# A conditioned transformer layer: FFN, two-branch sequence mixer, FFN

A Trainium2 kernel in Tile, and a series of changes to it. Each change is traced through the code, then its result is given.

The kernel runs one layer over 256 tokens of width 2048 in three stages, each with its own pools: a gated FFN, a mixer and a second gated FFN. `wtile` brings the matrix weights in through `nc.sync` DMAs and splits them into high and low parts, so that each `prod` on the Tensor engine is three matmuls accumulated in PSUM. Shift, scale and gate vectors come from `w_adaT`: `ada_jobs` makes a list of jobs, each multiplying one block (half a block in the mixer) by `scb` on the Vector engine and summing it into `acc`, and `fin` then adds the biases held in `bgt`. `finish` drains the remaining jobs, normalises the stage's output rows and adds them to `x`. The framework derives semaphore waits from the order in which the code reads and writes each tile, and it gives slots per tag.

## The inputs

The reference program's inputs, by name, type and shape:

~~~text
x: float32 [1, 256, 2048]
c: float32 [1, 2048]
w_ada: float32 [1, 2048, 18432]
b_ada: float32 [1, 18432]
ffn1_pre_g: float32 [1, 2048]
ffn1_post_g: float32 [1, 2048]
ffn1_w_gate: float32 [1, 2048, 5632]
ffn1_w_up: float32 [1, 2048, 5632]
ffn1_w_down: float32 [1, 5632, 2048]
mix_pre_g: float32 [1, 2048]
mix_post_g: float32 [1, 2048]
w_in: float32 [1, 2048, 7184]
gdn_conv_w: float32 [1, 4, 3072]
gdn_a_log: float32 [1, 8]
gdn_dt_bias: float32 [1, 8]
gdn_norm_g: float32 [1, 128]
w_out: float32 [1, 2048, 2048]
ffn2_pre_g: float32 [1, 2048]
ffn2_post_g: float32 [1, 2048]
ffn2_w_gate: float32 [1, 2048, 5632]
ffn2_w_up: float32 [1, 2048, 5632]
ffn2_w_down: float32 [1, 5632, 2048]
~~~

## The kernel

This version passes the check below. Parts that the changes do not touch are left out, as marked.

~~~python
from contextlib import ExitStack, nullcontext
import numpy as np
import concourse.bass as bass
import concourse.bacc as bacc
import concourse.tile as tile
from concourse import bass_utils, mybir
F32 = mybir.dt.float32
F32R = mybir.dt.float32r
I32 = mybir.dt.int32
BF16 = mybir.dt.bfloat16
AF = mybir.ActivationFunctionType
ALU = mybir.AluOpType
AX = mybir.AxisListType
PSUM = bass.MemoryType.PSUM
P = 128
SEQ = 256
NT = SEQ // P
D = 2048
KC = D // P
NF = 5632 // 512
PARTS = (range(0, 4), range(4, 8), range(8, NF))
W2 = 2 * P
EPS = 1e-6
SCALE = 128.0 ** -0.5
NEG = -1e30
MAGIC1 = float(0x5F3759DF)
MAGIC = float(0x5F3759DF - (3 << 23) - (1 << 31))
LEAD = 14
STEPS = ((0, 2), (2, 5), (5, 8), (8, 12), (12, 16))
DRAIN, EARLY = 2, 1
FILL1, FILL2, FILL3 = 0.52, 0.78, 0.2
RB, WB = 4, 4
NB4, NB2 = 7, 12
WARM = 18
APART = 2
OFF = 16
LAG_G, LAG_ROWS, LAG_SUMS = 6, 2, 4
BANKS6 = ["acc"] * 4 + ["mix"] * 2
LEVELS = (2, 4, 8, 16, 32, 64)
C_Z, C_AB, C_MQ, C_MK, C_MV = 3072, 4096, 4112, 5136, 6160
def constants():
    i = np.arange(P)
    f = np.float32
    c = {}
    c["ident"] = np.eye(P)
    c["ones"] = np.ones((P, P))
    c["tri"] = (i[:, None] <= i[None, :])
    c["emask"] = np.where(i[:, None] <= i[None, :], 0.0, NEG)
    c["m1"] = ((i[None, :] % 2 == 1) & (i[:, None] == i[None, :] - 1))
    for s in LEVELS:
        c[f"m{s}"] = ((i[:, None] // s) % 2 == 1) & (i[None, :] // s == i[:, None] // s - 1)
    sm = np.where(i[None, :] <= i[:, None], 0.0, NEG)
    c["smask"] = np.concatenate([sm, np.zeros((P, P)), sm], axis=1)
    inv = 500000.0 ** (-np.arange(0, 32, 2, dtype=np.float32) / np.float32(32))
    ang = np.arange(SEQ, dtype=np.float32)[:, None] * inv.astype(np.float32)[None, :]
    for n, v in (("cos", np.cos(ang)), ("sin", np.sin(ang))):
        c[n] = v.reshape(NT, P, 16).transpose(1, 0, 2).reshape(P, NT * 16)
    off, cols = {}, ([], [])
    for k, v in c.items():
        m = k[0] == "m" or k in ("emask", "smask")
        off[k] = (m, sum(w.shape[1] for w in cols[m]), v.shape[1])
        cols[m].append(v.astype(f))
    full, masks = (np.ascontiguousarray(np.concatenate(w, axis=1)) for w in cols)
    return full, masks.astype(mybir.dt.np(BF16)), off
CONST, MASKS, COFF = constants()
NC = CONST.shape[1]
class Layer:
    def __init__(self, nc, tc, dr):
        self.nc, self.tc, self.dr = nc, tc, dr
        self.jobs, self.credit = [], 0.0
        self.queues = ([], [], [])
        self.done = {}
    def step(self):
        for q in self.queues:
            while q:
                if next(q[0], True):
                    q.pop(0)
                    continue
                break
    def steps_left(self):
        while any(self.queues):
            self.step()
    def split(self, src, hi, lo):
        self.nc.scalar.copy(hi, src)
        self.nc.vector.tensor_tensor(lo, src, hi.bitcast(F32), op=ALU.subtract)
    def wtile(self, src):
        rows, cols = src.shape
        n, h = rows // P, 1024 // cols
        out = []
        for k in range(0, n, h):
            m = min(h, n - k)
            t = self.rawp.tile([P, h, cols], F32, name="raw", tag="raw")[:, :m]
            self.nc.sync.dma_start(t, src[k * P:(k + m) * P].rearrange("(c p) n -> p c n", p=P))
            hi = self.wp.tile([P, h, cols], F32R, name="whi", tag="whi")[:, :m]
            lo = self.wp.tile([P, h, cols], F32R, name="wlo", tag="wlo")[:, :m]
# ... lines 96 to 99 left out
    def prod(self, out, a, b, first, last):
        mm = self.nc.tensor.matmul
        mm(out, a[0], b[0], start=first, stop=False)
        mm(out, a[0], b[1], start=False, stop=False)
        return mm(out, a[1], b[0], start=False, stop=last)
    def unit(self, acc, rows, src, col, stat, pair=False):
        rows = list(rows)
        groups = [[r] for r in rows[:-2]] + ([rows[-2:]] if pair else [[r] for r in rows[-2:]])
        for g in groups:
            ws = [self.wtile(src[r * 512:(r + 1) * 512, col:col + 512]) for r in g]
            for t in range(NT):
                s = slice(t * P, (t + 1) * P)
                for r, w in zip(g, ws):
                    for c in range(4):
                        hi, lo = stat(r * 4 + c)
                        self.mm = self.prod(acc[t], (hi[:, s], lo[:, s]), w(c), r == rows[0] and c == 0,
                                            r == rows[-1] and c == 3)
                self.step()
    def bank(self, kind, shape):
        b = self.banks[kind]
        b.append(b.pop(0))
        return self.psum.tile(shape, F32, name=kind, tag=b[-1], bufs=4 if b[-1] == "acc" else 2)
    def new_acc(self, tag=None):
        if tag:
            self.banks["acc"] = [tag] * 2
        return [self.bank("acc", [P, 512]) for _ in range(NT)]
    def h_at(self, k):
        return self.hT[k // 4][0][:, k % 4], self.hT[k // 4][1][:, k % 4]
    def fill(self):
        if self.jobs:
            self.credit += self.rate
            while self.credit >= 1 and self.jobs:
                self.credit -= 1
                self.jobs.pop(0)()
    def after(self, eng):
        done = self.done.pop(eng, None)
        return self.tc.issue_after(done.ins) if done else nullcontext()
    def drain(self):
        while self.jobs:
            self.jobs.pop(0)()
    def ada_piece(self, acc, v, k, h):
        w = self.adap.tile([P, self.aw], F32, name="ada", tag="ada")
        r, cols = (v * KC + k) * P, slice(h * self.aw, (h + 1) * self.aw)
        self.nc.sync.dma_start(w, self.dr["w_adaT"][r:r + P, cols])
        with self.after("dve"):
            self.nc.vector.scalar_tensor_tensor(w, w, 1.0, self.scb[:, cols], op0=ALU.mult, op1=ALU.mult,
                                                accum_out=acc[:, h, k:k + 1])
    def ada_jobs(self, v, ks, fin):
        st, parts = {}, D // self.aw
        def job(k, h):
            def go():
                if (k, h) == (ks[0], 0):
                    st["acc"] = self.sm.tile([P, parts, KC], F32, name="am", tag="am", bufs=1)
                self.ada_piece(st["acc"], v, k, h)
                if (k, h) == (ks[-1], parts - 1):
                    fin(v, slice(ks[0], ks[-1] + 1), st["acc"])
            return go
        return [job(k, h) for k in ks for h in range(parts)]
    def k(self, name):
        m, o, n = COFF[name]
        if m:
            return self.masks[:, o:o + n]
        return self.cst[:, o:o + n] if o < W2 else self.mcst[:, o - W2:o - W2 + n]
    def fin(self, v, ks, acc):
        i, m = v // 3, v % 3
        out = (self.sh, self.d, self.gc)[m][i][:, ks]
        at = lambda n: self.bgt[:, n * KC + ks.start:n * KC + ks.stop]
        w = self.nc.vector
        w.tensor_tensor(out, acc[:, 0, ks], at(v), op=ALU.add)
        if acc.shape[1] == 2:
            w.tensor_tensor(out, out, acc[:, 1, ks], op=ALU.add)
        if m == 1:
            w.scalar_tensor_tensor(out, out, 1.0, at(9 + i), op0=ALU.add, op1=ALU.mult)
        if m == 2:
            w.scalar_tensor_tensor(out, out, 1.0 if i == 1 else 0.5, at(12 + i), op0=ALU.mult, op1=ALU.mult)
    def gate_rows(self, i, n):
        nc = self.nc
        G = self.tmp.tile([P, 512], F32, name="G", **self.gtag)
        def stages():
            dg = self.tmp.tile([P, 4, P], F32, name="dg", **self.junk)
            for c in range(4):
                k = n * 4 + c
                nc.vector.tensor_scalar(dg[:, c], self.k("ident"), self.gc[i][:, k:k + 1], None, op0=ALU.mult)
            for _ in range(LAG_ROWS):
                yield
            ps = self.bank("ms", [P, 4, P])
            for c in range(4):
                nc.tensor.matmul(ps[:, c], self.k("ones"), dg[:, c], start=True, stop=True)
            nc.scalar.copy(G, ps.rearrange("p c n -> p (c n)"))
            yield
        self.queues[2].append(stages())
        return G
    def spread_c(self):
        nc = self.nc
        one = self.tmp.tile([1, P], F32, name="one", **self.junk)
        nc.vector.memset(one, 1.0)
        for h in range(2):
            row = self.tmp.tile([1, D // 2], F32, name="row", tag="t4", bufs=2)
            nc.sync.dma_start(row, self.dr["c"][:, h * D // 2:(h + 1) * D // 2])
            for n in range(2):
                ps = self.bank("acc", [P, 512])
                nc.tensor.matmul(ps, one, row[:, n * 512:(n + 1) * 512], start=True, stop=True)
                o = h * D // 2 + n * 512
                nc.scalar.activation(self.scb[:, o:o + 512], ps, AF.Silu)
    def rsqrt(self, out, t, tag):
        v = self.nc.vector
        u = self.sm.tile(list(t.shape), F32, name="rq_u", tag=tag)
        v.tensor_scalar(out.bitcast(I32), t.bitcast(I32), 1, None, op0=ALU.logical_shift_right)
        v.tensor_scalar(out.bitcast(I32), out.bitcast(I32), -1.0, MAGIC, op0=ALU.mult, op1=ALU.add)
        for a2 in (64.0, 16.0, 4.0):
            v.scalar_tensor_tensor(u, out, a2, out, op0=ALU.mult, op1=ALU.mult)
            v.tensor_tensor(u, u, t, op=ALU.mult)
            last = v.scalar_tensor_tensor(out, u, 3.0, out, op0=ALU.subtract, op1=ALU.mult)
        return last
    def rsqrt1(self, out, t, tag):
        v = self.nc.vector
        u, tq = (self.sm.tile([P, 1], F32, name="rq_" + n, tag=tag + n) for n in "uq")
        v.tensor_scalar(out.bitcast(I32), t.bitcast(I32), 1, None, op0=ALU.logical_shift_right)
        v.tensor_scalar(out.bitcast(I32), out.bitcast(I32), -1.0, MAGIC1, op0=ALU.mult, op1=ALU.add)
        v.tensor_scalar(tq, t, -2.0 ** -13, None, op0=ALU.mult)
        for sc, c in ((t, 3.0), (t, 12.0), (tq, -3.0 / 32)):
            v.scalar_tensor_tensor(u, out, sc, out, op0=ALU.mult, op1=ALU.mult)
            last = v.scalar_tensor_tensor(out, u, c, out, op0=ALU.subtract, op1=ALU.mult)
        return last
    def rstd(self, parts, n, tag):
        s, r = (self.sm.tile([P, NT], F32, name=tag + m, tag=tag + m) for m in "sr")
        self.nc.vector.tensor_reduce(s, parts, axis=AX.X, op=ALU.add)
        self.nc.vector.tensor_scalar(s, s, 1.0 / n, EPS, op0=ALU.mult, op1=ALU.add)
        for t in range(NT):
            self.rsqrt1(r[:, t:t + 1], s[:, t:t + 1], tag)
        return r
    def new_h(self):
        self.hT = [[self.hp.tile([P, 4, SEQ], F32R, name=f"h{p}{g}", tag=f"h{p}{g}") for p in "hl"]
                   for g in range(4)]
    def diag(self, dg, t, s, eng=None):
        if eng:
            return eng.activation(dg[:, t], self.k("ident"), AF.Copy, scale=s[:, t:t + 1])
        return self.nc.vector.tensor_scalar(dg[:, t], self.k("ident"), s[:, t:t + 1], None, op0=ALU.mult)
    def warm(self):
        h = self.hT[3][0]
        with self.tc.issue_after(self.mm.ins):
            ps = self.bank("ms", [P, 512])
            for n in range(WARM):
                self.nc.tensor.matmul(ps, h[:, 0, :P], h[:, 0:2], start=True, stop=True)
    def make_h(self, i, terms, ks, ts=range(NT)):
        nc = self.nc
        s = slice(ts[0] * P, (ts[-1] + 1) * P)
        for j in range(ks[0] // 2, ks[-1] // 2 + 1):
            kk = [k for k in ks if k // 2 == j]
            m = len(kk)
            full = self.tmp.tile([P, 2, SEQ], F32, name="hfull", **self.junk)
            ps = self.bank("ms", [P, 2, SEQ])
            for e, k in enumerate(kk):
                for t in ts:
                    out = ps[:, e, t * P:(t + 1) * P]
                    if len(terms[0]) == 1:
                        nc.tensor.transpose(out, terms[0][0](t, k), self.k("ident"))
                        continue
                    for n, (src, dg) in enumerate(terms):
                        nc.tensor.matmul(out, src(t, k), dg[:, t], start=n == 0, stop=n == len(terms) - 1)
            for e, k in enumerate(kk):
                act = nc.scalar.activation(full[:, e, s], ps[:, e, s], AF.Identity, bias=self.sh[i][:, k:k + 1],
                                           scale=self.d[i][:, k:k + 1])
# ... lines 263 to 266 left out
    def square_sum(self, src, acc):
        junk = self.tmp.tile([P, 512], F32, name="junk", **self.junk)
        self.nc.scalar.activation(junk, src, AF.Square, accum_out=acc)
    def stats(self):
        return self.sm.tile([P, 4, NT, 4], F32, name="stats", tag="stats")
    def x_squares(self, st):
        for n in range(4):
            for t in range(NT):
                self.square_sum(self.x[:, t, n * 512:(n + 1) * 512], st[:, 3, t, n:n + 1])
                yield
    def y_block(self, n, t, y, src, st, G, nxt):
        v = self.nc.vector
        self.square_sum(src, st[:, 0, t, n:n + 1])
        if not nxt and n == 3:
            self.G3 = G
            return
        v.tensor_tensor(y, src, G, op=ALU.mult)
        if nxt:
            junk = self.tmp.tile([P, 512], F32, name="junk", **self.junk)
            v.scalar_tensor_tensor(junk, y, 2.0, self.x[:, t, n * 512:(n + 1) * 512], op0=ALU.mult, op1=ALU.mult,
                                   accum_out=st[:, 1, t, n:n + 1])
            self.square_sum(y, st[:, 2, t, n:n + 1])
    def finish(self, i, ys, st, first=None):
        self.drain()
        self.steps_left()
        nc = self.nc
        v = nc.vector
        x = lambda n, t: self.x[:, t, n * 512:(n + 1) * 512]
        def add(n, t):
            return v.scalar_tensor_tensor(x(n, t), ys[n][:, t], r[:, t:t + 1], x(n, t), op0=ALU.mult, op1=ALU.add)
        if first is None:
            r = self.sm.tile([P, NT], F32, name="ry", tag="ry")
            for t in range(NT):
                rt = r[:, t:t + 1]
                a = self.sm.tile([P, 1], F32, name="ra", tag="ra")
                v.tensor_reduce(a, st[:, 0, t], axis=AX.X, op=ALU.add)
                v.tensor_scalar(a, a, 1.0 / D, EPS, op0=ALU.mult, op1=ALU.add)
                self.rsqrt1(rt, a, "ra")
                for n in range(4):
                    if n == 3:
                        nc.gpsimd.tensor_tensor(ys[n][:, t], ys[n][:, t], self.G3, op=ALU.mult)
                    if t == 0 and n > 1:
                        u = self.tmp.tile([P, 512], F32, name="ry", tag="t4", bufs=2)
                        nc.scalar.activation(u, ys[n][:, t], AF.Copy, scale=rt)
                        nc.gpsimd.tensor_tensor(x(n, t), x(n, t), u, op=ALU.add)
                    else:
                        with self.tc.issue_after(self.tail.ins) if n == 1 and t == 0 else nullcontext():
                            add(n, t)
                    nc.sync.dma_start(self.dr["out"][t * P:(t + 1) * P, n * 512:(n + 1) * 512], x(n, t))
            return
        r, r2, rr = (self.sm.tile([P, NT], F32, name=m, tag=m) for m in ("fr", "fr2", "frr"))
        dg = self.tmp.tile([P, 2, NT, P], F32, name="dg", **self.junk)
        for t in range(NT):
            su, b = (self.sm.tile([P, 4], F32, name=m, tag=m) for m in ("su", "sb"))
            a = self.sm.tile([P, 1], F32, name="fa", tag="fa")
# ... lines 322 to 335 left out
        xk = cut(lambda t, k: x(k // 4, t)), dg[:, 0]
        yk = cut(lambda t, k: ys[k // 4][:, t]), dg[:, 1]
        xs = {}
        xsk = cut(lambda t, k: xs[t]),
# ... lines 340 to 344 left out
        def held(*after):
            st = ExitStack()
            for i in after:
                st.enter_context(self.tc.issue_after(i.ins))
            return st
        def chunk(k, ts):
            n = k // 4
            if n and k % 4 == 0:
                with held(ends[k - 5][1]):
                    for t in range(NT):
                        add(n, t)
                        xs[t] = self.tmp.tile([P, 512], F32, name="xs", **self.gtag)
                        nc.scalar.activation(xs[t], x(n, t), AF.Copy, scale=r2[:, t:t + 1])
            with held(*mms[-1:]):
                ends[k] = self.make_h(i + 1, (xsk,) if n else (xk, yk), (k,), ts)
        def weights(p):
            with held(*ends[p * 2 - 1] if 0 < p < 4 else ()):
                w[p] = self.wtile(src[p * W2:(p + 1) * W2, col:col + 512])
        def products(k, ts):
            hi, lo = self.h_at(k)
            for t in ts:
                s = slice(t * P, (t + 1) * P)
                mm = self.prod(acc[t], (hi[:, s], lo[:, s]), w[k // 2](k % 2), k == 0, k == KC - 1)
            mms.append(mm)
        todo = [(k, (t,)) for t in range(NT) for k in range(APART)] + [(k, range(NT)) for k in range(APART, KC)]
        for m in range(len(todo) + 2):
            if m < len(todo):
# ... lines 372 to 375 left out
            if m > 1:
                products(*todo[m - 2])
        dve = ends[KC - 1][1]
        with self.tc.issue_after(dve.ins):
            for t in range(NT):
                self.done["dve"] = add(0, t)
        return acc
    def ffn(self, i, wg, wu, wd, start=None, first=None):
# ... lines 384 to 387 left out
        def product(u, acc, place=None):
            m, n = u
            if m == "g":
                gT[n] = sl = place or self.tmp.tile([P, NT, 512], F32, name="silu", tag="t4", bufs=2)
                for t in range(NT):
                    nc.scalar.activation(sl[:, t], acc[t], AF.Silu)
                return
            sl = gT[n]
            for t in range(NT):
                nc.vector.tensor_tensor(sl[:, t], sl[:, t], acc[t], op=ALU.mult)
        def turn(n):
            sl, pss = gT[n], []
            for j in range(2):
                ps = self.bank("ms", [P, 2, SEQ])
                for e in range(2):
                    for t in range(NT):
                        c = j * 2 + e
                        nc.tensor.transpose(ps[:, e, t * P:(t + 1) * P], sl[:, t, c * P:(c + 1) * P], self.k("ident"))
                pss.append(ps)
            hi = self.gp.tile([P, 4, SEQ], F32R, name="ghi", tag="ghi")
            lo = self.gp.tile([P, 4, SEQ], F32R, name="glo", tag="glo")
            for j, ps in enumerate(pss):
                jj = slice(j * 2, j * 2 + 2)
                self.split(ps, hi[:, jj], lo[:, jj])
            gT[n] = (hi, lo)
        ys = [None] * 4
        st = self.stats()
        lead = self.lead(units[:LEAD], src, start, product, turn) if start else ()
        for nth, blocks in enumerate(PARTS):
# ... lines 417 to 432 left out
            for n in range(4):
                acc = self.new_acc()
                if last:
                    G = self.gate_rows(i, n)
                self.unit(acc, range(len(blocks)), wd[base * 512:], n * 512, stat, last and n == 3)
                if nth == 0:
                    ys[n] = self.tmp.tile([P, NT, 512], F32, name=f"y{n}", tag=f"y{n}")
                for t in range(NT):
                    y = ys[n][:, t]
                    if nth == 0:
                        nc.scalar.copy(y, acc[t])
                        continue
                    to = y if not last or i == n - 1 == 2 else self.tmp.tile([P, 512], F32, name="ysum", **self.junk)
# ... lines 446 to 449 left out
    def lead(self, units, src, start, product, turn):
# ... lines 451 to 453 left out
        for n, u in enumerate(units[2:]):
            pool, tag = (self.gp, "glo" if n % 2 else "ghi") if n < 8 else (self.tmp, f"y{n - 8}")
            part[u] = pool.tile([P, NT, 512], F32, name="part", tag=tag)
# ... lines 457 to 492 left out
    def tok_unit(self, col):
        acc = self.new_acc()
        self.unit(acc, range(4), self.dr["w_in"], col, self.h_at)
        return acc
    def conv_unit(self, which, half):
        nc = self.nc
        pre = self.tmp.tile([P, 4, SEQ], F32, name="qkv"[which] + "T", tag="b4", bufs=NB4)
# ... lines 500 to 515 left out
    def norm_sums(self, t, ss):
        nc = self.nc
        sq = self.tmp.tile([P, 4, SEQ], F32, name="sq", tag="b4", bufs=NB4)
# ... lines 519 to 528 left out
    def gates(self):
        nc = self.nc
        v = nc.vector
        one = lambda shp, n: self.yp.tile(shp, F32, name=n)
        S = [P, NT, 8]
        self.beta, g, G, t, e, p = (one(S, n) for n in ("beta", "g", "G", "gt", "ge", "gp_"))
        w = self.tmp.tile([P, KC, 16], F32, name="wab", tag="b2", bufs=NB2)
# ... lines 536 to 538 left out
        ab = self.tmp.tile([P, KC, 32], F32R, name="ab", tag="b2", bufs=NB2)
# ... lines 540 to 547 left out
        r = self.tmp.tile([P, SEQ], F32, name="abT", tag="b2", bufs=NB2)[0:32]
# ... lines 549 to 588 left out
    def z_unit(self, half, z, acc=None):
        nc = self.nc
        acc = acc or self.tok_unit(C_Z + half * 512)
        for t in range(NT):
            nc.scalar.activation(z[:, t].rearrange("p h d -> p (h d)"), acc[t], AF.Silu)
            nc.vector.tensor_tensor(z[:, t], z[:, t], self.ng[:, None, :].to_broadcast([P, 4, P]), op=ALU.mult)
    def gdn(self, half, qT, kT, vT, ssq, ssk, o):
# ... lines 596 to 600 left out
        sm = lambda n, shp=(P, NT, 4): self.sm.tile(list(shp), F32, name=n, tag=n)
        b2 = lambda n: self.tmp.tile(B4, F32, name=n, tag="b2", bufs=NB2)
# ... lines 603 to 606 left out
        def each(lhs, rhs):
            ps = ms()
            for p in range(4):
                mm(ps[:, p], lhs(p), rhs(p), start=True, stop=True)
            return ps
        def flip(src):
            ps = ms()
            for p in range(4):
                nc.tensor.transpose(ps[:, p], src(p), ident)
            return ps
        at = lambda t: lambda p: t[:, p]
        E, L, T, M, X = ([b2(n) for _ in range(NT)] for n in ("E", "L", "T", "M", "X"))
# ... lines 619 to 665 left out
        nc.scalar.copy(kt, flip(lambda p: kT[:, p, tok[0]]))
        v.tensor_tensor(w0, each(at(T[0]), at(vd[0])), bc(B[:, 0]), op=ALU.mult)
        yield
        ps = each(at(E[0]), at(w0))
        v.tensor_copy(o[:, 0], ps)
        v.tensor_tensor(w0, w0, bc(kd), op=ALU.mult)
        yield
        S = b2("S")
        nc.scalar.copy(S, each(at(kt), at(w0)))
        yield
        R, Q = b2("R"), b2("Q")
        v.tensor_tensor(R, each(lambda p: kT[:, p, tok[1]], at(S)), bc(self.eG[:, hs]), op=ALU.mult)
        v.tensor_tensor(R, vd[1], R, op=ALU.subtract)
        v.tensor_tensor(Q, each(lambda p: qT[:, p, tok[1]], at(S)), bc(self.eG[:, hs]), op=ALU.mult)
        yield
        w1 = b2("w1")
        v.tensor_tensor(w1, each(at(T[1]), at(R)), bc(B[:, 1]), op=ALU.mult)
        yield
        v.tensor_tensor(o[:, 1], each(at(E[1]), at(w1)), Q, op=ALU.add)
        yield
        ss, f = sm("oss"), sm("of")
        for u in range(NT):
            sq = b2("osq")
# ... lines 689 to 700 left out
    def kb(self, name):
        return self.k(name)[:, None, :].to_broadcast([P, 4, P])
    def gdn_gate(self, half, o, z):
# ... lines 704 to 708 left out
        for u in range(NT):
            ps = self.bank("ms", [P, 4, P])
            for p in range(4):
                nc.tensor.transpose(ps[:, p], o[:, u, p], self.k("ident"))
            s = slice(u * P, (u + 1) * P)
            self.split(ps, hi[:, :, s], lo[:, :, s])
        yield
    def rope_unit(self, col, name):
# ... lines 717 to 719 left out
        r = self.tmp.tile([P, NT, 4, P], F32, name=name + "r", tag="b4", bufs=NB4)
        for t in range(NT):
            nc.scalar.copy(r[:, t].rearrange("p h d -> p (h d)"), acc[t])
            a = acc[t].rearrange("p (h d) -> p h d", h=4)
            u = self.sm.tile([P, 4, 4, 16], F32, name="ru", tag="ru")
# ... lines 725 to 733 left out
    def moba(self, half, raw, V):
        nc = self.nc
        v = nc.vector
        mm = nc.tensor.matmul
        hi, lo = self.yT[2 + half]
        part = (slice(0, P), slice(P, 3 * P))
        ident = self.k("ident")
        ms = lambda n: self.bank("ms", [P, n])
        b2 = lambda n: self.tmp.tile([P, 3 * P], F32, name=n, tag="b2", bufs=NB2)
        qk = []
        for r in raw:
            t = self.tmp.tile([P, 4, SEQ], F32, name="mt", tag="b4", bufs=NB4)
            for j in range(2):
                ps = self.bank("ms", [P, 2, SEQ])
                for e in range(2):
                    for u in range(NT):
                        nc.tensor.transpose(ps[:, e, u * P:(u + 1) * P], r[:, u, j * 2 + e], ident)
                nc.scalar.copy(t[:, j * 2:j * 2 + 2], ps)
            qk.append(t)
# ... lines 753 to 755 left out
        def scores(p):
            ps = ms(3 * P)
            mm(ps[:, 0:P], qT[:, p, 0:P], kT[:, p, 0:P], start=True, stop=True)
            mm(ps[:, P:3 * P], qT[:, p, P:2 * P], kT[:, p], start=True, stop=True)
            s = st[p]["s"] = b2("S")
            v.tensor_tensor(s, ps, self.k("smask"), op=ALU.add)
            nb = st[p]["nb"] = self.sm.tile([P, 2], F32, name="nb", tag="nb")
            for t in range(NT):
                v.tensor_reduce(nb[:, t:t + 1], s[:, part[t]], axis=AX.X, op=ALU.max)
            v.tensor_scalar(nb, nb, -SCALE, None, op0=ALU.mult)
        def soft(p):
            s, nb = st[p]["s"], st[p]["nb"]
            den = self.sm.tile([P, 2], F32, name="den", tag="den")
            for t in range(NT):
                nc.scalar.activation(s[:, part[t]], s[:, part[t]], AF.Exp, bias=nb[:, t:t + 1], scale=SCALE,
                                     accum_out=den[:, t:t + 1])
            v.reciprocal(den, den)
            for t in range(NT):
                v.tensor_scalar(s[:, part[t]], s[:, part[t]], den[:, t:t + 1], None, op0=ALU.mult)
        def turn(p):
            s = st[p]["s"]
            ps = ms(3 * P)
            for b in range(3):
                nc.tensor.transpose(ps[:, b * P:(b + 1) * P], s[:, b * P:(b + 1) * P], ident)
            pt = st[p]["pt"] = b2("PT")
            nc.scalar.copy(pt, ps)
        def values(p):
            pt = st[p]["pt"]
            ps = ms(SEQ)
            mm(ps[:, 0:P], V[:, 0, p], pt[:, 0:P], start=True, stop=True)
            mm(ps[:, P:], V[:, 0, p], pt[:, P:2 * P], start=True, stop=False)
            mm(ps[:, P:], V[:, 1, p], pt[:, 2 * P:], start=False, stop=True)
            self.split(ps, hi[:, p], lo[:, p])
        stages = (scores, soft, turn, values)
        for n in range(4 + len(stages) - 1):
            for i, f in reversed(list(enumerate(stages))):
                if 0 <= n - i < 4:
                    f(n - i)
            yield
    def mixer(self, acc):
        nc = self.nc
        self.adt = self.yp.tile([P, 16], F32, name="adt")
        self.yT = [[self.yp.tile([P, 4, SEQ], F32R, name=f"yt{p}{g}") for p in "hl"] for g in range(4)]
        self.masks = self.yp.tile([P, MASKS.shape[1]], BF16, name="masks")
        nc.gpsimd.dma_start(self.masks, self.dr["masks"])
        self.mcst = self.yp.tile([P, NC - W2], F32, name="mcst")
        nc.gpsimd.dma_start(self.mcst, self.dr["const"][:, W2:])
        self.conv = self.yp.tile([P, 96], F32, name="convw")
        nc.gpsimd.dma_start(self.conv, self.dr["conv"])
        self.ng = self.yp.tile([P, P], F32, name="ng")
        nc.gpsimd.dma_start(self.ng, self.dr["ng"].broadcast_to([P, P]))
        t4 = lambda n: self.tmp.tile([P, NT, 4, P], F32, name=n, tag="b4", bufs=NB4)
        z0 = t4("z0")
        self.queues[0].append(self.gates())
        self.z_unit(0, z0, acc)
        qa, qb = self.queues[:2]
        for half in range(2):
            ssk, ssq = (self.sm.tile([P, NT, 4], F32, name="ss", tag="ss", bufs=4) for _ in range(2))
            kT = self.conv_unit(1, half)
            qb.append(self.norm_sums(kT, ssk))
            qT = self.conv_unit(0, half)
            qb.append(self.norm_sums(qT, ssq))
            vT = self.conv_unit(2, half)
            o = t4("o")
            qa.append(self.gdn(half, qT, kT, vT, ssq, ssk, o))
            if half == 0:
                qa.append(self.gdn_gate(0, o, z0))
        for half in range(2):
            kr = self.rope_unit(C_MK + half * 512, "k")
            qr = self.rope_unit(C_MQ + half * 512, "q")
            acc = self.tok_unit(C_MV + half * 512)
            V = t4("V")
            for t in range(NT):
                nc.scalar.copy(V[:, t].rearrange("p h d -> p (h d)"), acc[t])
            qb.append(self.moba(half, (kr, qr), V))
        z1 = t4("z1")
        self.z_unit(1, z1)
        qa.append(self.gdn_gate(1, o, z1))
        ys = []
        st = self.stats()
        qb.append(self.x_squares(st))
        stat = lambda k: (self.yT[k // 4][0][:, k % 4], self.yT[k // 4][1][:, k % 4])
        for n in range(4):
            acc = self.new_acc()
            G = self.gate_rows(1, n)
            self.unit(acc, (0, 2, 3, 1), self.dr["w_out"], n * 512, stat, n == 3)
            y = self.tmp.tile([P, NT, 512], F32, name=f"y{n}", tag="b4", bufs=NB4)
            ys.append(y)
            for t in range(NT):
                self.y_block(n, t, y[:, t], acc[t], st, G, True)
        return ys, st
    def pools(self, st, names):
        for n, (bufs, space) in names.items():
            kw = {"space": space} if space else {}
            setattr(self, n, st.enter_context(self.tc.tile_pool(name=n, bufs=bufs, reuse_waits="tile", **kw)))
    def run(self, stages=3):
        nc, tc, dr = self.nc, self.tc, self.dr
        with ExitStack() as st:
            self.pools(st, {"cp": (1, None), "rawp": (RB, None), "wp": (WB, None),
                            "hp": (1, None), "sm": (2, None), "psum": (1, PSUM)})
            self.banks = {"acc": BANKS6[:], "ms": ["ms"]}
            self.bgt = self.cp.tile([P, 15 * KC], F32, name="bgt")
            self.cst = self.cp.tile([P, W2], F32, name="cst")
            self.x = self.cp.tile([P, NT, D], F32, name="x")
            self.scb = self.cp.tile([P, D], F32, name="scb")
            self.sh, self.d, self.gc = ([self.cp.tile([P, KC], F32, name=f"{n}{i}") for i in range(3)]
                                        for n in ("sh", "d", "gc"))
            with ExitStack() as s1:
                self.aw = D
                self.pools(s1, {"gp": (4, None), "adap": (2, None), "tmp": (1, None)})
                self.gp.tile([P, OFF], F32, name="off", bufs=1)
                self.junk = {"tag": "junk", "bufs": 3}
                self.gtag = {"tag": "G", "bufs": 2}
                def start(k0, k1):
                    self.jobs = [f for v in (1, 0) for f in self.ada_jobs(v, range(k0, k1), self.fin)]
                self.spread_c()
                start(*STEPS[0])
                xs = self.sm.tile([P, NT, 4], F32, name="xs", tag="xs")
                self.jobs.pop(0)()
                nc.sync.dma_start(self.cst, dr["const"][:, :W2])
                nc.sync.dma_start(self.bgt, dr["bg"])
                for t in range(NT):
                    nc.sync.dma_start(self.x[:, t], dr["x"][t * P:(t + 1) * P])
                    for n in range(4):
                        self.square_sum(self.x[:, t, n * 512:(n + 1) * 512], xs[:, t, n:n + 1])
                self.jobs.pop(0)()
                r = self.rstd(xs, D, "rx")
                self.drain()
                self.new_h()
                def h(k0, k1):
                    xs = self.tmp.tile([P, NT, 512], F32, name="xs", tag="t4", bufs=2)
                    for t in range(NT):
                        nc.scalar.activation(xs[:, t, :(k1 - k0) * P], self.x[:, t, k0 * P:k1 * P], AF.Copy,
                                             scale=r[:, t:t + 1])
                    self.make_h(0, ((lambda t, k: xs[:, t, (k - k0) * P:(k - k0 + 1) * P],),), range(k0, k1))
                start.h = h
                ys, st = self.ffn(0, dr["w1g"], dr["w1u"], dr["w1d"], start)
                acc = self.finish(0, ys, st, (dr["w_in"], C_Z) if stages > 1 else None)
                if stages == 1:
                    return
            with ExitStack() as s2:
                self.aw = D // 2
                self.banks = {"acc": ["acc"], "ms": ["ms", "ms", "mix", "mix"]}
                self.pools(s2, {"yp": (1, None), "adap": (2, None), "tmp": (1, None)})
                self.junk = self.gtag = {"tag": "b2", "bufs": NB2}
                self.plan((5, 7, 6), FILL2)
                ys, st = self.mixer(acc)
                acc = self.finish(1, ys, st, (dr["w2g"], 0) if stages > 2 else None)
                if stages == 2:
                    return
            with ExitStack() as s3:
                self.aw = D
                self.banks = {"acc": BANKS6[:], "ms": ["ms"]}
                self.pools(s3, {"gp": (4, None), "adap": (2, None), "tmp": (1, None)})
                self.gp.tile([P, OFF], F32, name="off", bufs=1)
                self.junk = {"tag": "junk", "bufs": 3}
                self.gtag = {"tag": "G", "bufs": 2}
                self.plan((8,), FILL3)
                ys, st = self.ffn(2, dr["w2g"], dr["w2u"], dr["w2d"], first=acc)
                self.finish(2, ys, st)
    def plan(self, vs, rate):
        self.jobs, self.rate, self.credit = [], rate * 1024 / self.aw, 0.0
        for v in vs:
            self.jobs += self.ada_jobs(v, range(KC), self.fin)
def kernel(x, c, w_ada, b_ada, ffn1_pre_g, ffn1_post_g, ffn1_w_gate, ffn1_w_up, ffn1_w_down,
           mix_pre_g, mix_post_g, w_in, gdn_conv_w, gdn_a_log, gdn_dt_bias, gdn_norm_g, w_out,
           ffn2_pre_g, ffn2_post_g, ffn2_w_gate, ffn2_w_up, ffn2_w_down, stages=3):
    a = np.ascontiguousarray
    n = np.asarray
    cols = lambda v: n(v).reshape(-1, P).T
    ins = {
        "x": a(n(x)[0]), "c": a(n(c)), "w_adaT": a(n(w_ada)[0].T),
        "bg": a(np.concatenate([cols(b_ada), cols(ffn1_pre_g), cols(mix_pre_g), cols(ffn2_pre_g),
                                cols(ffn1_post_g), cols(mix_post_g), cols(ffn2_post_g)], axis=1)),
        "w1g": a(n(ffn1_w_gate)[0]), "w1u": a(n(ffn1_w_up)[0]), "w1d": a(n(ffn1_w_down)[0]),
        "w2g": a(n(ffn2_w_gate)[0]), "w2u": a(n(ffn2_w_up)[0]), "w2d": a(n(ffn2_w_down)[0]),
        "w_in": a(n(w_in)[0]), "w_out": a(n(w_out)[0]),
        "w_ab": a(n(w_in)[0][:, C_AB:C_MQ].reshape(KC, P, 16).transpose(1, 0, 2).reshape(P, KC * 16)),
        "conv": a(n(gdn_conv_w)[0].reshape(4, 24, P).transpose(2, 1, 0).reshape(P, 96)),
        "adt": a(np.concatenate([n(gdn_a_log), n(gdn_dt_bias)], axis=1)),
        "ng": a(n(gdn_norm_g)), "const": CONST, "masks": MASKS,
    }
    nc = bacc.Bacc("TRN2", target_bir_lowering=False, num_devices=1)
    dr = {k: nc.dram_tensor(k, v.shape, BF16 if k == "masks" else F32, kind="ExternalInput").ap()
          for k, v in ins.items()}
    dr["out"] = nc.dram_tensor("out", (SEQ, D), F32, kind="ExternalOutput").ap()
    with tile.TileContext(nc) as tc:
        Layer(nc, tc, dr).run(stages)
    r = bass_utils.run_bass_kernel_spmd(nc, [ins], core_ids=[0])
    return r.results[0]["out"].reshape(1, SEQ, D)
~~~

## The check

Each version is built for the chip and then run in the instruction-level simulator with its race detector on. The run must end, and the outputs must be finite and agree with the reference within bounds. A version can fail by a data race (a PSUM bank conflict among them), a semaphore race, a deadlock, NaN or inf, wrong values, a read of memory that it has not written, or a refusal by the build. The simulator fills memory that was never written with NaN and refuses most reads of bytes that still belong to an earlier tile. Tile gives a tile its slot at its first write; tiles of one tag take their slots in the order in which the code first writes them, while other ready work may be reordered; a deadlock over slots is found when the kernel is built.

## Change 1, to the kernel above

~~~diff
--- before.py
+++ after.py
@@ -27,13 +27,14 @@
 MAGIC = float(0x5F3759DF - (3 << 23) - (1 << 31))
 LEAD = 14
 STEPS = ((0, 2), (2, 5), (5, 8), (8, 12), (12, 16))
+FIRST = 2
 DRAIN, EARLY = 2, 1
 FILL1, FILL2, FILL3 = 0.52, 0.78, 0.2
 RB, WB = 4, 4
 NB4, NB2 = 7, 12
 WARM = 18
 APART = 2
-OFF = 16
+OFF = 48
 LAG_G, LAG_ROWS, LAG_SUMS = 6, 2, 4
 BANKS6 = ["acc"] * 4 + ["mix"] * 2
 LEVELS = (2, 4, 8, 16, 32, 64)
@@ -138,23 +139,23 @@
         while self.jobs:
             self.jobs.pop(0)()
     def ada_piece(self, acc, v, k, h):
-        w = self.adap.tile([P, self.aw], F32, name="ada", tag="ada")
-        r, cols = (v * KC + k) * P, slice(h * self.aw, (h + 1) * self.aw)
+        w = self.adap.tile([P, D // 2], F32, name="ada", tag="ada")
+        r, cols = (v * KC + k) * P, slice(h * D // 2, (h + 1) * D // 2)
         self.nc.sync.dma_start(w, self.dr["w_adaT"][r:r + P, cols])
         with self.after("dve"):
             self.nc.vector.scalar_tensor_tensor(w, w, 1.0, self.scb[:, cols], op0=ALU.mult, op1=ALU.mult,
                                                 accum_out=acc[:, h, k:k + 1])
     def ada_jobs(self, v, ks, fin):
-        st, parts = {}, D // self.aw
+        st = {}
         def job(k, h):
             def go():
                 if (k, h) == (ks[0], 0):
-                    st["acc"] = self.sm.tile([P, parts, KC], F32, name="am", tag="am", bufs=1)
+                    st["acc"] = self.sm.tile([P, 2, KC], F32, name="am", tag="am", bufs=1)
                 self.ada_piece(st["acc"], v, k, h)
-                if (k, h) == (ks[-1], parts - 1):
+                if (k, h) == (ks[-1], 1):
                     fin(v, slice(ks[0], ks[-1] + 1), st["acc"])
             return go
-        return [job(k, h) for k in ks for h in range(parts)]
+        return [job(k, h) for k in ks for h in range(2)]
     def k(self, name):
         m, o, n = COFF[name]
         if m:
@@ -165,9 +166,8 @@
         out = (self.sh, self.d, self.gc)[m][i][:, ks]
         at = lambda n: self.bgt[:, n * KC + ks.start:n * KC + ks.stop]
         w = self.nc.vector
-        w.tensor_tensor(out, acc[:, 0, ks], at(v), op=ALU.add)
-        if acc.shape[1] == 2:
-            w.tensor_tensor(out, out, acc[:, 1, ks], op=ALU.add)
+        w.tensor_tensor(out, acc[:, 0, ks], acc[:, 1, ks], op=ALU.add)
+        w.tensor_tensor(out, out, at(v), op=ALU.add)
         if m == 1:
             w.scalar_tensor_tensor(out, out, 1.0, at(9 + i), op0=ALU.add, op1=ALU.mult)
         if m == 2:
@@ -794,14 +794,14 @@
             yield
     def mixer(self, acc):
         nc = self.nc
+        self.conv = self.yp.tile([P, 96], F32, name="convw")
+        nc.gpsimd.dma_start(self.conv, self.dr["conv"])
         self.adt = self.yp.tile([P, 16], F32, name="adt")
         self.yT = [[self.yp.tile([P, 4, SEQ], F32R, name=f"yt{p}{g}") for p in "hl"] for g in range(4)]
         self.masks = self.yp.tile([P, MASKS.shape[1]], BF16, name="masks")
         nc.gpsimd.dma_start(self.masks, self.dr["masks"])
         self.mcst = self.yp.tile([P, NC - W2], F32, name="mcst")
         nc.gpsimd.dma_start(self.mcst, self.dr["const"][:, W2:])
-        self.conv = self.yp.tile([P, 96], F32, name="convw")
-        nc.gpsimd.dma_start(self.conv, self.dr["conv"])
         self.ng = self.yp.tile([P, P], F32, name="ng")
         nc.gpsimd.dma_start(self.ng, self.dr["ng"].broadcast_to([P, P]))
         t4 = lambda n: self.tmp.tile([P, NT, 4, P], F32, name=n, tag="b4", bufs=NB4)
@@ -861,8 +861,7 @@
             self.sh, self.d, self.gc = ([self.cp.tile([P, KC], F32, name=f"{n}{i}") for i in range(3)]
                                         for n in ("sh", "d", "gc"))
             with ExitStack() as s1:
-                self.aw = D
-                self.pools(s1, {"gp": (4, None), "adap": (2, None), "tmp": (1, None)})
+                self.pools(s1, {"gp": (4, None), "adap": (3, None), "tmp": (1, None)})
                 self.gp.tile([P, OFF], F32, name="off", bufs=1)
                 self.junk = {"tag": "junk", "bufs": 3}
                 self.gtag = {"tag": "G", "bufs": 2}
@@ -871,16 +870,17 @@
                 self.spread_c()
                 start(*STEPS[0])
                 xs = self.sm.tile([P, NT, 4], F32, name="xs", tag="xs")
-                self.jobs.pop(0)()
-                nc.sync.dma_start(self.cst, dr["const"][:, :W2])
-                nc.sync.dma_start(self.bgt, dr["bg"])
+                for n in range(FIRST):
+                    self.jobs.pop(0)()
                 for t in range(NT):
                     nc.sync.dma_start(self.x[:, t], dr["x"][t * P:(t + 1) * P])
                     for n in range(4):
                         self.square_sum(self.x[:, t, n * 512:(n + 1) * 512], xs[:, t, n:n + 1])
-                self.jobs.pop(0)()
+                    self.jobs.pop(0)()
+                nc.sync.dma_start(self.cst, dr["const"][:, :W2])
+                nc.sync.dma_start(self.bgt, dr["bg"])
+                self.drain()
                 r = self.rstd(xs, D, "rx")
-                self.drain()
                 self.new_h()
                 def h(k0, k1):
                     xs = self.tmp.tile([P, NT, 512], F32, name="xs", tag="t4", bufs=2)
@@ -894,7 +894,6 @@
                 if stages == 1:
                     return
             with ExitStack() as s2:
-                self.aw = D // 2
                 self.banks = {"acc": ["acc"], "ms": ["ms", "ms", "mix", "mix"]}
                 self.pools(s2, {"yp": (1, None), "adap": (2, None), "tmp": (1, None)})
                 self.junk = self.gtag = {"tag": "b2", "bufs": NB2}
@@ -904,9 +903,8 @@
                 if stages == 2:
                     return
             with ExitStack() as s3:
-                self.aw = D
                 self.banks = {"acc": BANKS6[:], "ms": ["ms"]}
-                self.pools(s3, {"gp": (4, None), "adap": (2, None), "tmp": (1, None)})
+                self.pools(s3, {"gp": (4, None), "adap": (3, None), "tmp": (1, None)})
                 self.gp.tile([P, OFF], F32, name="off", bufs=1)
                 self.junk = {"tag": "junk", "bufs": 3}
                 self.gtag = {"tag": "G", "bufs": 2}
@@ -914,7 +912,7 @@
                 ys, st = self.ffn(2, dr["w2g"], dr["w2u"], dr["w2d"], first=acc)
                 self.finish(2, ys, st)
     def plan(self, vs, rate):
-        self.jobs, self.rate, self.credit = [], rate * 1024 / self.aw, 0.0
+        self.jobs, self.rate, self.credit = [], rate, 0.0
         for v in vs:
             self.jobs += self.ada_jobs(v, range(KC), self.fin)
 def kernel(x, c, w_ada, b_ada, ffn1_pre_g, ffn1_post_g, ffn1_w_gate, ffn1_w_up, ffn1_w_down,
~~~

The change computes each w_adaT block in two half-width pieces with three adap buffers in both ffn stages, pops jobs before and between the x loads, issues the cst and bgt loads after them, raises OFF, and loads conv first in mixer. Two things are to be checked: whether bgt is written before any fin reads it, and whether both halves of acc are complete when fin adds them.

`start(*STEPS[0])` lists jobs for `v = 1` first, with `k` in 0 and 1 and two pieces each: (0, 0), (0, 1), (1, 0), (1, 1). The fourth meets `if (k, h) == (ks[-1], 1):` and calls `fin`. `for n in range(FIRST):` pops two jobs, the pop after x tile 0 takes the third, and the pop after x tile 1 takes the fourth.

That `fin` runs `w.tensor_tensor(out, out, at(v), op=ALU.add)` on columns 16 and 17 of `bgt`, then reads `at(9 + i)`, columns 144 and 145. `nc.sync.dma_start(self.bgt, dr["bg"])` stands after the x loop, so the code reads `bgt` before its only load. The dependency recorded is write after read: the load waits for the Vector engine, and the read waits for no write.

The four pieces put their sums in `acc[:, h, k:k + 1]` for both `h` and both `k`, all ahead of `fin`, so both halves of `acc` are complete in the columns that `fin` reads. `bgt` alone is read unwritten, and `d[0]` is built from it.

Verdict: it reads memory that it has not written, or goes out of bounds.

Result: the version read memory that it had not written, or went out of bounds.

~~~text
RuntimeError: Attempt to read data for sbuf tensor bgt_73 (id: 6) accessed memory that's uninitialized
~~~

## Change 2, to the kernel above

~~~diff
--- before.py
+++ after.py
@@ -27,6 +27,7 @@
 MAGIC = float(0x5F3759DF - (3 << 23) - (1 << 31))
 LEAD = 14
 STEPS = ((0, 2), (2, 5), (5, 8), (8, 12), (12, 16))
+FIRST = 2
 DRAIN, EARLY = 2, 1
 FILL1, FILL2, FILL3 = 0.52, 0.78, 0.2
 RB, WB = 4, 4
@@ -138,23 +139,23 @@
         while self.jobs:
             self.jobs.pop(0)()
     def ada_piece(self, acc, v, k, h):
-        w = self.adap.tile([P, self.aw], F32, name="ada", tag="ada")
-        r, cols = (v * KC + k) * P, slice(h * self.aw, (h + 1) * self.aw)
+        w = self.adap.tile([P, D // 2], F32, name="ada", tag="ada")
+        r, cols = (v * KC + k) * P, slice(h * D // 2, (h + 1) * D // 2)
         self.nc.sync.dma_start(w, self.dr["w_adaT"][r:r + P, cols])
         with self.after("dve"):
             self.nc.vector.scalar_tensor_tensor(w, w, 1.0, self.scb[:, cols], op0=ALU.mult, op1=ALU.mult,
                                                 accum_out=acc[:, h, k:k + 1])
     def ada_jobs(self, v, ks, fin):
-        st, parts = {}, D // self.aw
+        st = {}
         def job(k, h):
             def go():
                 if (k, h) == (ks[0], 0):
-                    st["acc"] = self.sm.tile([P, parts, KC], F32, name="am", tag="am", bufs=1)
+                    st["acc"] = self.sm.tile([P, 2, KC], F32, name="am", tag="am", bufs=1)
                 self.ada_piece(st["acc"], v, k, h)
-                if (k, h) == (ks[-1], parts - 1):
+                if (k, h) == (ks[-1], 1):
                     fin(v, slice(ks[0], ks[-1] + 1), st["acc"])
             return go
-        return [job(k, h) for k in ks for h in range(parts)]
+        return [job(k, h) for k in ks for h in range(2)]
     def k(self, name):
         m, o, n = COFF[name]
         if m:
@@ -165,9 +166,8 @@
         out = (self.sh, self.d, self.gc)[m][i][:, ks]
         at = lambda n: self.bgt[:, n * KC + ks.start:n * KC + ks.stop]
         w = self.nc.vector
-        w.tensor_tensor(out, acc[:, 0, ks], at(v), op=ALU.add)
-        if acc.shape[1] == 2:
-            w.tensor_tensor(out, out, acc[:, 1, ks], op=ALU.add)
+        w.tensor_tensor(out, acc[:, 0, ks], acc[:, 1, ks], op=ALU.add)
+        w.tensor_tensor(out, out, at(v), op=ALU.add)
         if m == 1:
             w.scalar_tensor_tensor(out, out, 1.0, at(9 + i), op0=ALU.add, op1=ALU.mult)
         if m == 2:
@@ -861,8 +861,7 @@
             self.sh, self.d, self.gc = ([self.cp.tile([P, KC], F32, name=f"{n}{i}") for i in range(3)]
                                         for n in ("sh", "d", "gc"))
             with ExitStack() as s1:
-                self.aw = D
-                self.pools(s1, {"gp": (4, None), "adap": (2, None), "tmp": (1, None)})
+                self.pools(s1, {"gp": (4, None), "adap": (4, None), "tmp": (1, None)})
                 self.gp.tile([P, OFF], F32, name="off", bufs=1)
                 self.junk = {"tag": "junk", "bufs": 3}
                 self.gtag = {"tag": "G", "bufs": 2}
@@ -871,16 +870,17 @@
                 self.spread_c()
                 start(*STEPS[0])
                 xs = self.sm.tile([P, NT, 4], F32, name="xs", tag="xs")
-                self.jobs.pop(0)()
+                for n in range(FIRST):
+                    self.jobs.pop(0)()
                 nc.sync.dma_start(self.cst, dr["const"][:, :W2])
                 nc.sync.dma_start(self.bgt, dr["bg"])
                 for t in range(NT):
                     nc.sync.dma_start(self.x[:, t], dr["x"][t * P:(t + 1) * P])
                     for n in range(4):
                         self.square_sum(self.x[:, t, n * 512:(n + 1) * 512], xs[:, t, n:n + 1])
-                self.jobs.pop(0)()
+                    self.jobs.pop(0)()
+                self.drain()
                 r = self.rstd(xs, D, "rx")
-                self.drain()
                 self.new_h()
                 def h(k0, k1):
                     xs = self.tmp.tile([P, NT, 512], F32, name="xs", tag="t4", bufs=2)
@@ -894,7 +894,6 @@
                 if stages == 1:
                     return
             with ExitStack() as s2:
-                self.aw = D // 2
                 self.banks = {"acc": ["acc"], "ms": ["ms", "ms", "mix", "mix"]}
                 self.pools(s2, {"yp": (1, None), "adap": (2, None), "tmp": (1, None)})
                 self.junk = self.gtag = {"tag": "b2", "bufs": NB2}
@@ -904,9 +903,8 @@
                 if stages == 2:
                     return
             with ExitStack() as s3:
-                self.aw = D
                 self.banks = {"acc": BANKS6[:], "ms": ["ms"]}
-                self.pools(s3, {"gp": (4, None), "adap": (2, None), "tmp": (1, None)})
+                self.pools(s3, {"gp": (4, None), "adap": (4, None), "tmp": (1, None)})
                 self.gp.tile([P, OFF], F32, name="off", bufs=1)
                 self.junk = {"tag": "junk", "bufs": 3}
                 self.gtag = {"tag": "G", "bufs": 2}
@@ -914,7 +912,7 @@
                 ys, st = self.ffn(2, dr["w2g"], dr["w2u"], dr["w2d"], first=acc)
                 self.finish(2, ys, st)
     def plan(self, vs, rate):
-        self.jobs, self.rate, self.credit = [], rate * 1024 / self.aw, 0.0
+        self.jobs, self.rate, self.credit = [], rate, 0.0
         for v in vs:
             self.jobs += self.ada_jobs(v, range(KC), self.fin)
 def kernel(x, c, w_ada, b_ada, ffn1_pre_g, ffn1_post_g, ffn1_w_gate, ffn1_w_up, ffn1_w_down,
~~~

The change computes each w_adaT block in two half-width pieces everywhere, gives adap four buffers in both ffn stages, makes fin add two partial sums, and pops FIRST jobs before the x loads and one after each. Two things are to be checked: whether bgt is written before the first fin reads it, and whether the pieces h = 0 and h = 1 together cover all columns of scb.

The list from `start(*STEPS[0])` holds eight jobs, four for `v = 1` and then four for `v = 0`. The two popped by `for n in range(FIRST):` are (0, 0) and (0, 1); they run `ada_piece`, which touches `w`, `scb` and `acc`, and do not call `fin`. The `cst` and `bgt` loads come next. The pop after x tile 0 takes (1, 0), and the pop after x tile 1 takes (1, 1), the first job to call `fin`. Its reads of `at(1)` and `at(9)` follow the load in the code, so they wait for that DMA. The fin of `v = 0` comes later, in `self.drain()`. Every read of `bgt` has its write before it.

`D // 2` is 1024, so `h = 0` takes columns 0 to 1023 and `h = 1` takes 1024 to 2047, the same slice of `w_adaT` and of `scb`. `spread_c` writes `scb` in four blocks of 512, all 2048 columns. Each piece sums into its own `acc[:, h, k:k + 1]`, and `fin` adds the two halves. Four slots of 4 KiB fill the 16 KiB that two of 8 KiB held.

Verdict: it passes the check.

Result: the version passed the check.

## Change 3, on top of change 2

~~~diff
--- before.py
+++ after.py
@@ -34,7 +34,7 @@
 NB4, NB2 = 7, 12
 WARM = 18
 APART = 2
-OFF = 16
+OFF = 48
 LAG_G, LAG_ROWS, LAG_SUMS = 6, 2, 4
 BANKS6 = ["acc"] * 4 + ["mix"] * 2
 LEVELS = (2, 4, 8, 16, 32, 64)
@@ -794,14 +794,14 @@
             yield
     def mixer(self, acc):
         nc = self.nc
+        self.conv = self.yp.tile([P, 96], F32, name="convw")
+        nc.gpsimd.dma_start(self.conv, self.dr["conv"])
         self.adt = self.yp.tile([P, 16], F32, name="adt")
         self.yT = [[self.yp.tile([P, 4, SEQ], F32R, name=f"yt{p}{g}") for p in "hl"] for g in range(4)]
         self.masks = self.yp.tile([P, MASKS.shape[1]], BF16, name="masks")
         nc.gpsimd.dma_start(self.masks, self.dr["masks"])
         self.mcst = self.yp.tile([P, NC - W2], F32, name="mcst")
         nc.gpsimd.dma_start(self.mcst, self.dr["const"][:, W2:])
-        self.conv = self.yp.tile([P, 96], F32, name="convw")
-        nc.gpsimd.dma_start(self.conv, self.dr["conv"])
         self.ng = self.yp.tile([P, P], F32, name="ng")
         nc.gpsimd.dma_start(self.ng, self.dr["ng"].broadcast_to([P, P]))
         t4 = lambda n: self.tmp.tile([P, NT, 4, P], F32, name=n, tag="b4", bufs=NB4)
@@ -861,7 +861,7 @@
             self.sh, self.d, self.gc = ([self.cp.tile([P, KC], F32, name=f"{n}{i}") for i in range(3)]
                                         for n in ("sh", "d", "gc"))
             with ExitStack() as s1:
-                self.pools(s1, {"gp": (4, None), "adap": (4, None), "tmp": (1, None)})
+                self.pools(s1, {"gp": (4, None), "adap": (3, None), "tmp": (1, None)})
                 self.gp.tile([P, OFF], F32, name="off", bufs=1)
                 self.junk = {"tag": "junk", "bufs": 3}
                 self.gtag = {"tag": "G", "bufs": 2}
@@ -879,6 +879,8 @@
                     for n in range(4):
                         self.square_sum(self.x[:, t, n * 512:(n + 1) * 512], xs[:, t, n:n + 1])
                     self.jobs.pop(0)()
+                nc.sync.dma_start(self.cst, dr["const"][:, :W2])
+                nc.sync.dma_start(self.bgt, dr["bg"])
                 self.drain()
                 r = self.rstd(xs, D, "rx")
                 self.new_h()
@@ -904,7 +906,7 @@
                     return
             with ExitStack() as s3:
                 self.banks = {"acc": BANKS6[:], "ms": ["ms"]}
-                self.pools(s3, {"gp": (4, None), "adap": (4, None), "tmp": (1, None)})
+                self.pools(s3, {"gp": (4, None), "adap": (3, None), "tmp": (1, None)})
                 self.gp.tile([P, OFF], F32, name="off", bufs=1)
                 self.junk = {"tag": "junk", "bufs": 3}
                 self.gtag = {"tag": "G", "bufs": 2}
~~~

The change reduces adap to three buffers in both ffn stages, raises OFF to 48, moves the conv load to the front of mixer, and adds a second load of cst and bgt after the x loads. Two things are to be checked: whether the second write of bgt is ordered against the reads in fin, and whether three adap slots suffice for the pieces without a deadlock.

Both loads name the one tile `self.bgt`. In code order it is written before the x loop, read by the `fin` of `v = 1` in the pop after x tile 1, written again, and read by the `fin` of `v = 0` inside `self.drain()`. The Trainium skill's page "DMA: Bandwidth & Descriptors" states that a shared queue does not order two DMAs and that the completion semaphore does. The framework orders the write after write, write after read and read after write on this tile with such waits, so the four accesses stay in sequence. Both writes carry the same bytes.

A piece's `w` is written by one DMA and used by one `scalar_tensor_tensor`; its sum then lives in `acc`. For its slot, the fourth piece's DMA waits for the first piece's product, which needs its own earlier DMA, `scb` and `acc`. The second `bgt` load waits for a `fin` whose four piece DMAs stand ahead of it on `nc.sync`. The next `acc`, at `bufs=1`, waits for that same `fin`. Every wait points backwards, so three slots close no circle.

Verdict: it passes the check.

Result: the version passed the check.

## Change 4, on top of change 2

~~~diff
--- before.py
+++ after.py
@@ -870,8 +870,7 @@
                 self.spread_c()
                 start(*STEPS[0])
                 xs = self.sm.tile([P, NT, 4], F32, name="xs", tag="xs")
-                for n in range(FIRST):
-                    self.jobs.pop(0)()
+                self.jobs.pop(0)()
                 nc.sync.dma_start(self.cst, dr["const"][:, :W2])
                 nc.sync.dma_start(self.bgt, dr["bg"])
                 for t in range(NT):
~~~

The change replaces the loop that pops FIRST jobs before the cst and bgt loads with a single pop, leaving the pop after each x load and the later drain in place. Two things are to be checked: whether every job left in the list has run before make_h reads sh and d, and whether bgt is written before fin reads it.

The list holds eight jobs for `STEPS[0]`, four for `v = 1` and four for `v = 0`. One is popped before the loads and one after each of the two x tiles, three in all: (0, 0), (0, 1) and (1, 0) of `v = 1`. `self.drain()` loops `while self.jobs:` and runs the other five, among them both jobs that call `fin`. Those write columns 0 and 1 of `d[0]` and then of `sh[0]`. `def h(k0, k1):`, through which `make_h(0, ...)` is reached, stands after the drain, so the `activation` that reads `sh` and `d` follows those writes in the code and waits for them.

`nc.sync.dma_start(self.bgt, dr["bg"])` stands after the single pop and ahead of the x loop. The first `fin` belongs to the fourth job, (1, 1) of `v = 1`, which now runs as the first job of the drain. Its reads of `at(1)` and `at(9)` come after the load in the code and wait for that DMA to complete. The second `fin` runs four jobs later. Both find `bgt` written.

Verdict: it passes the check.

Result: the version passed the check.

## Change 5, on top of change 3

~~~diff
--- before.py
+++ after.py
@@ -802,6 +802,8 @@
         nc.gpsimd.dma_start(self.masks, self.dr["masks"])
         self.mcst = self.yp.tile([P, NC - W2], F32, name="mcst")
         nc.gpsimd.dma_start(self.mcst, self.dr["const"][:, W2:])
+        self.conv = self.yp.tile([P, 96], F32, name="convw")
+        nc.gpsimd.dma_start(self.conv, self.dr["conv"])
         self.ng = self.yp.tile([P, P], F32, name="ng")
         nc.gpsimd.dma_start(self.ng, self.dr["ng"].broadcast_to([P, P]))
         t4 = lambda n: self.tmp.tile([P, NT, 4, P], F32, name=n, tag="b4", bufs=NB4)
@@ -872,8 +874,6 @@
                 xs = self.sm.tile([P, NT, 4], F32, name="xs", tag="xs")
                 for n in range(FIRST):
                     self.jobs.pop(0)()
-                nc.sync.dma_start(self.cst, dr["const"][:, :W2])
-                nc.sync.dma_start(self.bgt, dr["bg"])
                 for t in range(NT):
                     nc.sync.dma_start(self.x[:, t], dr["x"][t * P:(t + 1) * P])
                     for n in range(4):
~~~

The change adds a second convw tile and conv load in mixer after the mcst load, and removes the cst and bgt loads that precede the x loads, leaving those that follow them. Two things are to be checked: whether the second convw tile can take its slot in yp, and whether bgt is written before every fin that the popped jobs call.

Both convw tiles come from `self.conv = self.yp.tile([P, 96], F32, name="convw")` in a pool with one buffer, so they share a tag and a slot. The first is written by one DMA, and `self.conv` is rebound before the first `conv_unit` call. Its release depends on that DMA alone, so the second load takes the slot once the first has landed. This place holds.

For `v = 1` the jobs run (0, 0), (0, 1), (1, 0), (1, 1), and the last calls `fin`. `FIRST` is 2, so two run ahead of the x loop, and the loop's two pops take the other two. The `fin` at `t = 1` reads `at(1)`, columns 16 and 17 of `bgt`, and then `at(9)`. With the loads ahead of the loop removed, the one write of `bgt` follows the loop in the code. The framework makes that load wait for the read, and nothing makes the read wait for data. The Vector engine reads `bgt` unwritten in the first stage, before `mixer` is reached.

Verdict: it reads memory that it has not written, or goes out of bounds.

Result: the version read memory that it had not written, or went out of bounds.

~~~text
RuntimeError: Attempt to read data for sbuf tensor bgt_73 (id: 6) accessed memory that's uninitialized
~~~

## Change 6, to the kernel above

~~~diff
--- before.py
+++ after.py
@@ -253,7 +253,7 @@
                 for t in ts:
                     out = ps[:, e, t * P:(t + 1) * P]
                     if len(terms[0]) == 1:
-                        nc.tensor.transpose(out, terms[0][0](t, k), self.k("ident"))
+                        self.mm = nc.tensor.transpose(out, terms[0][0](t, k), self.k("ident"))
                         continue
                     for n, (src, dg) in enumerate(terms):
                         nc.tensor.matmul(out, src(t, k), dg[:, t], start=n == 0, stop=n == len(terms) - 1)
@@ -283,8 +283,8 @@
         v.tensor_tensor(y, src, G, op=ALU.mult)
         if nxt:
             junk = self.tmp.tile([P, 512], F32, name="junk", **self.junk)
-            v.scalar_tensor_tensor(junk, y, 2.0, self.x[:, t, n * 512:(n + 1) * 512], op0=ALU.mult, op1=ALU.mult,
-                                   accum_out=st[:, 1, t, n:n + 1])
+            self.cross = v.scalar_tensor_tensor(junk, y, 2.0, self.x[:, t, n * 512:(n + 1) * 512], op0=ALU.mult,
+                                                op1=ALU.mult, accum_out=st[:, 1, t, n:n + 1])
             self.square_sum(y, st[:, 2, t, n:n + 1])
     def finish(self, i, ys, st, first=None):
         self.drain()
@@ -299,6 +299,7 @@
             for t in range(NT):
                 rt = r[:, t:t + 1]
                 a = self.sm.tile([P, 1], F32, name="ra", tag="ra")
+                (nc.gpsimd, v)[t].tensor_tensor(ys[3][:, t], ys[3][:, t], self.G3, op=ALU.mult)
                 v.tensor_reduce(a, st[:, 0, t], axis=AX.X, op=ALU.add)
                 v.tensor_scalar(a, a, 1.0 / D, EPS, op0=ALU.mult, op1=ALU.add)
                 self.rsqrt1(rt, a, "ra")
~~~

The change records the transpose of make_h in self.mm and the product of y_block in self.cross, and adds to finish a multiplication of ys[3] by G3 ahead of each row sum. Two things are to be checked: whether warm can be issued after the instruction that self.mm then holds, and whether each ys[3][:, t] is multiplied by G3 exactly once before its use.

`self.mm` now also receives the handle of `nc.tensor.transpose`, an instruction of the Tensor engine like the matmul that `unit` stores there. `with self.tc.issue_after(self.mm.ins):` in `warm` adds an ordering edge from it to the matmuls of that block. The handle exists before `warm` reads it, so the edge runs from earlier code to later code and closes no circle. It changes no value. `self.cross` stores a handle and leaves its instruction's operands alone.

In `y_block`, the case `if not nxt and n == 3:` keeps `G` in `self.G3` and returns ahead of the product, so `ys[3]` reaches the last `finish` ungated. The added line multiplies `ys[3][:, t]` by `self.G3`, on `nc.gpsimd` for `t = 0` and on `v` for `t = 1`. The block under `if n == 3:` remains and multiplies the same tile by `self.G3` again. The framework orders the two through `ys[3]`, so both take effect. Columns 1536 to 2047 of both row tiles carry the gate squared into `x` and `out`.

Verdict: it gives wrong values.

Result: the version gave wrong values.

~~~text
output 0 (1, 256, 2048): relative error 3.097e-01 (under 2e-2 is asked for); farthest at (0, 136, 1949): -10.399439811706543 for 4.316620349884033
~~~
